# A change to a kernel

A Trainium2 kernel in raw Bass. Each change is traced through the code before it is run; then its result is given, and at the end why.

## The inputs

From the reference program:

~~~python
D_MODEL = 1024
BATCH = 1
SEQ = 512
DEPTH = 2
GRID_W = 64
N_MIXERS = 2
NA_HEADS = 16
NA_HEAD_DIM = D_MODEL // NA_HEADS
NA_KH = 8
NA_KW = 16
DA_HEADS = 8
DA_HEAD_DIM = D_MODEL // (2 * DA_HEADS)
Q_BLOCK = 128
T5_BUCKETS = 32
T5_MAX_DIST = 128
D_FF = 2816
CONV_WIDTH = 3
PLE_DIM = 256
N_NORMS = 5
N_A_LAYERS = (DEPTH + 1) // 2
N_B_LAYERS = DEPTH // 2
EPS = 1e-6
DEPTH_2 = 1
CHUNK = 64
HEAD_DIM = 64
N_MIX_HEADS = D_MODEL // HEAD_DIM
MLA_HEADS = N_MIX_HEADS // 4
RWKV_HEADS = (N_MIX_HEADS - MLA_HEADS) // 2
GDN_HEADS = N_MIX_HEADS - MLA_HEADS - RWKV_HEADS
RWKV_WIDTH = RWKV_HEADS * HEAD_DIM
MLA_WIDTH = MLA_HEADS * HEAD_DIM
GDN_WIDTH = GDN_HEADS * HEAD_DIM
MIX_WIDTH = RWKV_WIDTH + MLA_WIDTH + GDN_WIDTH
RWKV_DECAY_LORA = 64
RWKV_ICLR_LORA = 64
RWKV_GATE_LORA = 128
RWKV_GN_EPS = 64e-5
MLA_NOPE_DIM = 64
MLA_ROPE_DIM = 32
MLA_QK_DIM = MLA_NOPE_DIM + MLA_ROPE_DIM
MLA_V_DIM = HEAD_DIM
MLA_Q_LORA = 256
MLA_KV_LORA = 128
ROPE_BASE = 10000.0
def setup_inputs(seed=0):
    out = dict(first_inputs(seed))
    for name, value in second_inputs(seed + 1).items():
        if name != "x":
            out[name + "_2"] = value
    return out
def setup_inputs(seed=0):
    import zlib
    import numpy as np
    out = dict(_drawn_inputs(seed))
    spreads = {}
    factors = {'t5_table': 3.665,
     'ffn_conv_b': 3.503,
     'rwkv_w2_2': 8.0,
     'rwkv_a0_2': 8.0,
     'rwkv_k_k_2': 2.976,
     'rwkv_k_a_2': 2.774,
     'rwkv_gn_g_2': 8.0,
     'rwkv_gn_b_2': 53.357,
     'mla_q_norm_g_2': 8.0,
     'mla_w_uq_2': 2.777,
     'mla_kv_norm_g_2': 8.0,
     'mla_q_qk_g_2': 8.0,
     'mla_k_qk_g_2': 8.0,
     'gdn_o_norm_g_2': 7.171,
     'ln_ffn_g_2': 4.636,
     'rwkv_r_k_2': 2.807}
    for name, (base, spread) in spreads.items():
        noise = np.random.default_rng([zlib.crc32(name.encode()), seed]).standard_normal(out[name].shape)
        drawn = base * np.exp(spread * noise) if base else spread * noise
        out[name] = jnp.asarray(drawn.astype(out[name].dtype))
    for name, factor in factors.items():
        out[name] = (out[name] * factor).astype(out[name].dtype)
    return out
~~~

## The kernel

This version passes the check below. Parts that the changes do not touch are left out, as marked.

~~~python
import math
from collections import namedtuple
from contextlib import ExitStack
import numpy as np
import concourse.bass as bass
from concourse import mybir
F32 = mybir.dt.float32
F32R = mybir.dt.float32r
I32 = mybir.dt.int32
ALU = mybir.AluOpType
ACT = mybir.ActivationFunctionType
AX = mybir.AxisListType
LN_EXP = "natural_log_exp_and_others"
P = 128
S = 512
TT = S // P
# ... lines 17 to 33 left out
CHUNK = 64
NCH = S // CHUNK
MIX_T = 3
MLA_HEADS, MLA_QK, MLA_NOPE, MLA_ROPE = 4, 96, 64, 32
# ... lines 38 to 71 left out
def constants():
# ... lines 73 to 85 left out
    for lv in range(6):
# ... lines 87 to 98 left out
    pair = np.zeros((P, 3, P), np.float32)
# ... lines 100 to 107 left out
def mla_constants():
# ... lines 109 to 118 left out
    half = MLA_ROPE // 2
# ... lines 120 to 129 left out
class Program:
    def __init__(self, nc, ctx, dram):
        self.nc, self.dram = nc, dram
        self.sb = lambda name, shape, dt=F32: ctx.enter_context(nc.sbuf_tensor(name, shape, dt))
# ... lines 134 to 136 left out
        self.H = self.sb("H", [P, DT, S])
# ... lines 138 to 148 left out
    def c(self, name, rows=slice(0, P)):
        at, n = CONSTS[name]
        return self.const[rows, at:at + n]
    def p(self, name, j=0, rows=slice(0, P)):
        return self.par[rows, PARAMS[name] + j:PARAMS[name] + j + 1]
    def refill(self, sp, n, after=0):
# ... lines 155 to 167 left out
class Stage:
# ... lines 169 to 186 left out
    def ps(self, name, shape):
# ... lines 188 to 573 left out
def neighborhood(k, st, sp_, banks, sb, rhs, out):
# ... lines 575 to 587 left out
    t_ps = banks[:, 5:7, :].rearrange("p h (n q) -> p (h n) q", q=P)
# ... lines 589 to 596 left out
    def slot(t, h):
        return 2 * (t % 2) + h
    def half(h):
        return slice(64 * h, 64 * h + 64)
# ... lines 601 to 728 left out
    def vector(dve):
# ... lines 730 to 779 left out
        for j in range(DT):
            dve.wait_ge(sp_.rhs_rounded, j + 1)
            dve.scalar_tensor_tensor(out=sp_.lo(rhs[j]), in0=k.X[:, j, :], scalar=k.p("g00", j), in1=sp_.hi(rhs[j]).bitcast(F32),
                                     op0=ALU.mult, op1=ALU.subtract).then_inc(sp_.rhs_split, 1)
# ... lines 784 to 819 left out
    def scalar(act):
        def round_ahead(tile):
            sp_.round_chunk(act, 0, AT[tile] + SLOTS)
        def exponentials(t):
            for h in range(2):
                act.wait_ge(maxed, 2 * t + h + 1)
                for b in range(NB):
                    act.activation(e[:, slot(t, h), b, :], e[:, slot(t, h), b, :], ACT.Exp, bias=nmax[:, slot(t, h), b:b + 1],
                                   accum_out=tot[:, slot(t, h), b:b + 1]).then_inc(exped, 1)
        def weights_out(t, h):
# ... lines 830 to 832 left out
            act.activation(et[:, h, :, :], t_ps[:, :, :], ACT.Copy).then_inc(t_free, 1)
        def values_out(t):
# ... lines 835 to 837 left out
            act.activation(vt[:, :, :], t_ps[:, :, :], ACT.Copy).then_inc(t_free, 1)
# ... lines 839 to 889 left out
def differential(k, st, sp_, banks, sb, rhs, out, at, rhs_at):
# ... lines 891 to 908 left out
    heads = sb("heads", [P, 2, S])
# ... lines 910 to 914 left out
    t_ps = banks[:, 5, :].rearrange("p (t s) -> p t s", s=P)
# ... lines 916 to 935 left out
    def half(m):
        return slice(64 * m, 64 * m + 64)
# ... lines 938 to 1059 left out
    def vector(dve):
# ... lines 1061 to 1076 left out
        def split_qk(c):
            kind, h = ORDER[c]
            if kind < 2:
                dve.wait_ge(qk_rounded, ROUNDED.index(c) + 1)
                dve.tensor_tensor(lo[kind][:, h % 2, :], (qb, kb)[kind][:, h % 2, :], hi[:, 2 * kind + h % 2, :].bitcast(F32), ALU.subtract).then_inc(qk_split, 1)
# ... lines 1082 to 1110 left out
        def heads_lo(h):
            dve.wait_ge(out_rounded, h + 1)
            dve.tensor_tensor(sp_.lo(out[h]), heads[:, h % 2, :], sp_.hi(out[h]).bitcast(F32), ALU.subtract).then_inc(out_split, 1)
# ... lines 1114 to 1148 left out
    def scalar(act):
# ... lines 1150 to 1158 left out
        def weights_out(n):
# ... lines 1160 to 1162 left out
            act.activation(wt[:, n % LAG_O, :, :], t_ps, ACT.Copy).then_inc(t_free, 1)
        def values_out(h):
# ... lines 1165 to 1167 left out
            act.activation(vt[:, :, :], t_ps, ACT.Copy).then_inc(t_free, 1)
# ... lines 1169 to 1176 left out
        def head_out(h):
# ... lines 1178 to 1181 left out
            act.activation(heads[:, h % 2, :], o_ps, ACT.Copy).then_inc(o_out, 1)
            act.wait_ge(o_out, h + 1)
            act.activation(sq[:, h % 2, :], heads[:, h % 2, :], ACT.Square).then_inc(squared, 1)
        def round_head(h):
            act.wait_ge(normed, h + 1)
            act.activation(sp_.hi(out[h]), heads[:, h % 2, :], ACT.Copy).then_inc(out_rounded, 1)
# ... lines 1188 to 1232 left out
    def lo_x(dve, j):
        dve.wait_ge(sp_.rhs_rounded, rhs_at + j + 1)
        dve.scalar_tensor_tensor(out=sp_.lo(rhs[j]), in0=k.X[:, j, :], scalar=k.p("g10", j), in1=sp_.hi(rhs[j]).bitcast(F32),
                                 op0=ALU.mult, op1=ALU.subtract).then_inc(sp_.rhs_split, 1)
# ... lines 1237 to 1242 left out
def layer_tail(k, st, sp_, banks, pt, sb, layer, wo_slot, one, two, att, nxt):
# ... lines 1244 to 1281 left out
    def slot(norm, j):
# ... lines 1283 to 1290 left out
    def tensor(pe):
        def weights(c):
            pe.wait_ge(k.chunk_split, g0 + c + 1)
        def wo(pe, j, first, end):
# ... lines 1295 to 1298 left out
            for b in range(first, end):
                mm = sp_.multiply(pe, banks[:, j % 4, :], WO + j, b, wo_slot[b], b == 0, b == DT - 1)
                if j == DT - 1 and b == 3:
                    for pair in range(3):
                        pe.wait_ge(s["wo_gathered"], pair + 1)
# ... lines 1304 to 1375 left out
        for pair in range(2):
            pe.wait_ge(s["out_gathered"], pair + 1)
# ... lines 1378 to 1382 left out
        for pair in range(2, 4):
            pe.wait_ge(s["out_gathered"], pair + 1)
# ... lines 1385 to 1407 left out
    def scalar(act):
# ... lines 1409 to 1422 left out
        def normed(norm, j):
            act.wait_ge(s["added"], DT * norm + j + 1)
            act.activation(sp_.hi(slot(norm, j)), k.X[:, j, :], ACT.Copy, scale=k.p(gains[norm][1], j)).then_inc(sp_.rhs_rounded, 1)
# ... lines 1426 to 1488 left out
    def vector(dve):
        def split_embedding(at, n):
            for b in range(PLE_T):
                dve.wait_ge(s["pt_rounded"], n + b + 1)
                dve.tensor_tensor(sp_.lo(at[b]), pt[:, b, :], sp_.hi(at[b]).bitcast(F32),
                                  ALU.subtract).then_inc(s["pt_split"], 1)
        def lo(norm, j):
            dve.wait_ge(sp_.rhs_rounded, RHS + (DT if norm == 0 else 2 * DT + FT) + j + 1)
            dve.scalar_tensor_tensor(out=sp_.lo(slot(norm, j)), in0=k.X[:, j, :], scalar=k.p(gains[norm][1], j),
                                     in1=sp_.hi(slot(norm, j)).bitcast(F32), op0=ALU.mult,
                                     op1=ALU.subtract).then_inc(sp_.rhs_split, 1)
# ... lines 1500 to 1545 left out
        def gather(pair):
            dve.wait_ge(s["out_squared"], 2 * pair + 2)
            dve.tensor_tensor(k.H[:, 2 * pair, :], k.H[:, 2 * pair, :], k.H[:, 2 * pair + 1, :], ALU.add).then_inc(s["out_gathered"], 1)
# ... lines 1549 to 1586 left out
def layers(k):
    with Stage(k, "l") as st:
# ... lines 1589 to 1597 left out
        def under(prefix, ctx):
            return lambda name, shape, dt=F32: ctx.enter_context(k.nc.sbuf_tensor(f"{prefix}_{name}", shape, dt))
# ... lines 1600 to 1641 left out
def mixer_inputs(k, pi, kr, bi, ki, pc, rows2, cols):
    order = in2_order()
    shifted = [c for c in range(IN_T) if order[c] not in (MISC, G_GATE, G_GATE + 1, G_GATE + 2, M_Q, M_Q + 1, M_KV)]
    with Stage(k, "in2") as st:
# ... lines 1646 to 1673 left out
        with k.nc.Block() as block:
# ... lines 1675 to 1678 left out
            def _(pe):
# ... lines 1680 to 1687 left out
                def key_sums(i):
                    pe.wait_ge(s["kk_squared"], i + 1)
                    pe.wait_ge(s["ln_done"], i) if i else pe.wait_ge(s["gates"], 2 * MIX_T)
                    pe.matmul(bank_a, k.c("heads"), sq, start=True, stop=True).then_inc(s["ss_done"], 1)
                def bonus_sums(i):
# ... lines 1693 to 1695 left out
                    pe.matmul(bank_c, k.c("heads"), pi[:, R_K + i, :], start=True, stop=True).then_inc(s["bs_done"], 1)
# ... lines 1697 to 1702 left out
                def delta_sums(n):
# ... lines 1704 to 1708 left out
                    pe.matmul(side[:, n % 2, :], k.c("heads"), sqs[n % 3], start=True, stop=True).then_inc(s["g_ss_done"], 1)
# ... lines 1710 to 1846 left out
            def _(dve):
# ... lines 1848 to 1873 left out
                def decays(i):
# ... lines 1875 to 1880 left out
                    dve.tensor_tensor(ld, cw, ld, ALU.subtract).then_inc(s["cum"], 1)
# ... lines 1882 to 1905 left out
                def decay_sums():
# ... lines 1907 to 1914 left out
                    dve.tensor_tensor(gl.rearrange("p (c l) -> p c l", l=CHUNK),
                                      g3[:, :, CHUNK - 1:CHUNK].broadcast_to([6, NCH, CHUNK]), g3, ALU.subtract).then_inc(s["gl_done"], 1)
# ... lines 1917 to 1950 left out
                dve.wait_ge(s["bank_free"], IN_T)
        k.g += IN_T
def chunk_operators(k, pi, bi, kr, ki, mt, n0, pc, el, rows, cols):
    U8 = 2 * TT
    LV = 5
    HALF = TT * CHUNK
# ... lines 1957 to 1963 stand in the diff
        wu = st.sb("wu", [P, U8, P])
        di = st.sb("di", [P, NCH, CHUNK])
        akr = st.sb("akr", [P, 2, U8, 2, CHUNK])
        v_tok = st.sb("v_tok", [P, 2, TT, P])
        b_tok = st.sb("b_tok", [P, TT, P])
        ki_tok = st.sb("ki_tok", [P, TT, P])
# ... lines 1970 to 1980 stand in the diff
        DIAG = ((0, 0), (1, 1)), ((0, 1), (1, 0))
        def delta(i):
            return i >= MIX_T
        def bank(i, n):
            if i == 0 and n < 6:
                n = (n + 4) % 6
# ... lines 1987 to 1994 left out
            return el[:, i - MIX_T, :] if delta(i) else pc[:, i, :]
        def b_of(i):
            return v_tok[:, i % 2, :, :] if delta(i) else b_tok[:, :, :]
        def tiles(x):
            return x.rearrange("p (t s) -> p t s", s=P)
        def units(bk):
# ... lines 2001 to 2006 stand in the diff
            return mask.unsqueeze(1).broadcast_to([P, n, CHUNK])
        def level(lv):
            return k.c("levels")[:, lv * CHUNK:(lv + 1) * CHUNK]
        def chunk_of(t, c):
            return slice(t * P + c * CHUNK, t * P + c * CHUNK + CHUNK)
        with k.nc.Block() as block:
            @block.tensor
            def _(pe):
                def turn(src, bk, done):
                    for t in range(TT):
                        mm = pe.transpose(units(bk)[:, t, :], src(t), k.c("ident"))
                    mm.then_inc(s[done], 1)
                def by_keys(lhs, rhs, banks, cols):
                    for t in range(TT):
                        for pair in DIAG:
                            for h, c in pair:
                                mm = pe.matmul(ps[half(c), banks[h], t * cols:(t + 1) * cols], lhs(h, t, c), rhs(h, t, c), start=True, stop=True)
                    return mm
                def setup_rows(i):
# ... lines 2026 to 2028 left out
                    elif i == MIX_T + 1:
                        pe.wait_ge(s["ar_out"], 2 * MIX_T + 2)
                    else:
                        pe.wait_ge(s["a_out"], 2 * i)
                    pe.matmul(ps[:, bank(i, 0), :], bb, rows[1][64:70, :], start=True, stop=True).then_inc(s["bb_done"], 1)
                    if i < MIX_T + 2:
                        pe.wait_ge(s["key_out"], (3, 5)[i - MIX_T])
                    else:
                        pe.wait_ge(s["ar_out"], 2 * i - 1)
                    pe.matmul(ps[:, bank(i, 1), :], bb, rows[2][64:70, :], start=True, stop=True).then_inc(s["bb_done"], 1)
                def setup_tokens(i):
                    if delta(i):
# ... lines 2041 to 2043 left out
                        else:
                            pe.wait_ge(s["ar_out"], 2 * i)
# ... lines 2046 to 2055 left out
                    else:
                        if i == 0:
                            pe.wait_ge(s["a_out"], 2)
# ... lines 2059 to 2063 left out
                        if i == 0:
                            pe.wait_ge(s["ar_out"], 1)
# ... lines 2066 to 2068 left out
                def setup_a(i):
# ... lines 2070 to 2080 left out
                    by_keys(lambda h, t, c: kr[half(h), i % MIX_T, t, 0, c * CHUNK:(c + 1) * CHUNK],
                            lambda h, t, c: keys(i)[half(h), chunk_of(t, c)], (bank(i, n), bank(i, n + 1)), CHUNK).then_inc(s["a_ps"], 1)
                def setup_ar(i):
# ... lines 2084 to 2089 left out
                    pe.wait_ge(s["a_out"], 2 * i + 1)
                    by_keys(lambda h, t, c: keys(i)[half(h), chunk_of(t, c)],
                            lambda h, t, c: kr[half(h), i % MIX_T, t, :, c * CHUNK:(c + 1) * CHUNK], (bank(i, n), bank(i, n + 1)), P).then_inc(s["ar_ps"], 1)
                def setup_akr(i):
                    if i:
                        pe.wait_ge(s["a_out"], 2 * i + 2)
                        pe.wait_ge(s["ar_out"], 2 * i + 1)
                    else:
                        pe.wait_ge(s["ar_out"], 2)
                        pe.wait_ge(s["tok_out"], 1)
                    by_keys(lambda h, t, c: ki[half(h), i, chunk_of(t, c)],
                            lambda h, t, c: kr[half(h), i, t, :, c * CHUNK:(c + 1) * CHUNK], (bank(i, 6), bank(i, 7)), P).then_inc(s["akr_ps"], 1)
                def setup_x1(i):
                    pe.wait_ge(s["ar_out"], 2 * i + 2)
# ... lines 2104 to 2106 left out
                    for u in range(U8):
                        h, t = divmod(u, TT)
                        for c in range(2):
                            mm = pe.matmul(compact(bank(i, 8))[half(c), u, :], akr[half(c), i % 2, u, 0, :], v_tok[half(c), i % 2, t, half(h)],
                                           start=True, stop=True)
                    mm.then_inc(s["x1_ps"], 1)
                def setup_keys(i):
# ... lines 2114 to 2116 left out
                    else:
                        pe.wait_ge(s["a_out"], 2 * (i + 1) + 2)
                    turn(lambda t: keys(i)[:, t * P:t * P + P], key_bank(i, 0), "keys_turned")
                    pe.wait_ge(s["scaled"], 2 * i + 2)
                    if i == 2:
                        pe.wait_ge(s["ar_out"], 2 * (i + 1) + 1)
                    turn(lambda t: ki[:, i, t * P:t * P + P], key_bank(i, 1), "keys_turned")
                def finish_wu(i):
                    pe.wait_ge(s["u_out"], LV * (i + 1))
                    if not delta(i):
                        pe.wait_ge(s["x1_out"], i + 1)
                    if i:
                        pe.wait_ge(s["yn_out"], 2 * i)
                    for t in range(TT):
# ... lines 2131 to 2137 stand in the diff
                    for t in range(TT):
                        for pair in DIAG:
                            for c, h in pair:
                                pe.matmul(ps[half(h), F0 + c, t * CHUNK:(t + 1) * CHUNK], wu[half(c), TT * h + t, 0:64], ar[half(c), i % 2, TT * h + t, 1, :],
                                          start=True, stop=True)
                    if not delta(i):
                        pe.wait_ge(s["key_out"], 2 * i + 1)
                    for t in range(TT):
                        for pair in DIAG:
                            for c, h in pair:
                                mm = pe.matmul(ps[half(h), F0 + c, HALF + t * 64:HALF + (t + 1) * 64], wu[half(c), TT * h + t, 0:64],
                                               b_of(i)[half(c), t, half(h)], start=True, stop=True)
                    mm.then_inc(s["qm_ps"], 1)
                def finish_yn(i):
# ... lines 2152 to 2155 left out
                    for t in range(TT):
                        for pair in DIAG:
                            if not delta(i):
                                for c, h in pair:
                                    pe.matmul(ps[half(h), F0 + c, t * CHUNK:(t + 1) * CHUNK], v_tok[half(c), i % 2, t, half(h)], akr[half(c), i % 2, TT * h + t, 1, :],
                                              start=True, stop=False)
                            for c, h in pair:
                                pe.matmul(ps[half(h), F0 + c, t * CHUNK:(t + 1) * CHUNK], wu[half(c), TT * h + t, 64:128], ar[half(c), i % 2, TT * h + t, 1, :],
                                          start=delta(i), stop=True)
                    for t in range(TT):
                        for pair in DIAG:
                            if not delta(i):
                                for c, h in pair:
                                    pe.matmul(ps[half(h), F0 + c, HALF + t * 64:HALF + (t + 1) * 64], ki_tok[half(c), t, half(h)], v_tok[half(c), i % 2, t, half(h)],
                                              start=True, stop=False)
                            for c, h in pair:
# ... lines 2172 to 2211 stand in the diff
                    else:
                        setup_akr(0)
                    invert_p(i, 0)
                    if i:
                        finish_qm(i - 1)
                    else:
# ... lines 2218 to 2239 stand in the diff
                    invert_p(i, 4)
                    if not delta(i):
                        setup_keys(i)
                finish_wu(PAIRS - 1)
                finish_qm(PAIRS - 1)
                finish_yn(PAIRS - 1)
            @block.scalar
            def _(act):
# ... lines 2248 to 2250 left out
                def tokens(i):
# ... lines 2252 to 2256 left out
                    if i >= 2:
                        act.wait_ge(s["wu_ps"], i - 1)
                    act.wait_ge(s["turned"], 2 * i + 1)
                    act.activation(kx[:, i % 2, :, 0:64].rearrange("p (h t) d -> p t h d", h=2),
                                   units(bank(i, 0)).rearrange("p t (h d) -> p t h d", h=2), ACT.Copy).then_inc(s["tok_out"], 1)
# ... lines 2262 to 2264 left out
                    act.activation(v_tok[:, i % 2, :, :], units(bank(i, 1)), ACT.Copy).then_inc(s["tok_out"], 1)
                def x1(i):
                    act.wait_ge(s["x1_ps"], i + 1)
                    act.activation(kx[:, i % 2, :, 64:128], compact(bank(i, 8)), ACT.Copy).then_inc(s["x1_out"], 1)
                def keys_out(i):
# ... lines 2270 to 2272 left out
                    act.activation(b_of(i), units(key_bank(i, 0)), ACT.Copy).then_inc(s["key_out"], 1)
                    act.wait_ge(s["keys_turned"], 2 * i + 2)
                    act.activation(ki_tok[:, :, :], units(key_bank(i, 1)), ACT.Copy).then_inc(s["key_out"], 1)
                def wu_out(i):
                    act.wait_ge(s["wu_ps"], i + 1)
                    if i:
                        act.wait_ge(s["yn_ps"], i)
                    both = ps[:, F0:F1 + 1, :].rearrange("p h (t d) -> p (h t) d", d=P)
                    if delta(i):
                        act.activation(wu[:, :, 64:128], both[:, :, 64:128], ACT.Copy).then_inc(s["wu_out"], 1)
                        act.activation(wu[:, :, 0:64], both[:, :, 0:64], ACT.Copy, scale=-1.0).then_inc(s["wu_out"], 1)
                    else:
                        act.activation(wu[:, 0:TT, :], both[:, 0:TT, :], ACT.Copy, scale=-1.0).then_inc(s["wu_out"], 1)
                        act.activation(wu[:, TT:U8, :], both[:, TT:U8, :], ACT.Copy, scale=-1.0).then_inc(s["wu_out"], 1)
                def yn_out(i):
                    act.wait_ge(s["yn_ps"], i + 1)
                    two = ps[:, F0:F1 + 1, :]
                    act.activation(values(i).rearrange("p (t c l) -> p c t l", c=2, l=CHUNK),
                                   two[:, :, 0:HALF].rearrange("p c (t l) -> p c t l", l=CHUNK), ACT.Copy).then_inc(s["yn_out"], 1)
                    act.activation(n0[:, i, :, :].rearrange("p (t c) d -> p c t d", c=2),
                                   two[:, :, HALF:S].rearrange("p c (t d) -> p c t d", d=64), ACT.Copy).then_inc(s["yn_out"], 1)
                def xt_out(i, lv):
                    n = LV * i + lv
# ... lines 2296 to 2303 stand in the diff
                    nxt = i + 1 < PAIRS
                    xt_out(i, 0)
                    if i:
                        wu_out(i - 1)
                    else:
                        x1(0)
                    if nxt and delta(i + 1):
                        queries(i + 1)
                    xt_out(i, 1)
# ... lines 2313 to 2316 left out
                    xt_out(i, 2)
                    xt_out(i, 3)
                    xt_out(i, 4)
# ... lines 2320 to 2323 left out
                wu_out(PAIRS - 1)
                yn_out(PAIRS - 1)
            @block.gpsimd
            def _(pool):
                def diagonal(i):
# ... lines 2329 to 2332 left out
                    pool.tensor_tensor(di[:, :, :], k.c("ident2").unsqueeze(1).broadcast_to([P, NCH, CHUNK]),
                                       end(i).unsqueeze(2).broadcast_to([P, NCH, CHUNK]), ALU.mult).then_inc(s["di_done"], 1)
                def decay_masks(i):
                    pool.wait_ge(s["exped"], 2 * (i - MIX_T) + 2)
                    pool.tensor_tensor(dec[:, :, :], dec[:, :, :], over(k.c("strict_low")), ALU.mult).then_inc(s["dmask"], 1)
                    pool.tensor_tensor(dect[:, :, :], dect[:, :, :], over(k.c("incl_up")), ALU.mult).then_inc(s["dmask"], 1)
# ... lines 2339 to 2345 left out
                def mask(i, lv):
                    n = LV * i + lv
                    if n:
                        pool.wait_ge(s["xt_ps"], n)
                    if lv == 0:
                        pool.wait_ge(s["a_out"], 2 * i + 2)
                    pool.tensor_tensor(M, A[i % 2], over(level(lv + 1)), ALU.mult).then_inc(s["masked"], 1)
# ... lines 2353 to 2370 left out
            def _(dve):
# ... lines 2372 to 2374 left out
                def delta_rows(i):
                    n = i - MIX_T
                    dve.wait_ge(s["bb_done"], 2 * n + 1)
                    dve.tensor_tensor(kr[:, n, :, 0, :], tiles(keys(i)), tiles(ps[:, bank(i, 0), :]), ALU.mult).then_inc(s["kb_out"], 1)
                    dve.wait_ge(s["bb_done"], 2 * n + 2)
                    dve.wait_ge(s["keys_turned"], 2 * n + 2)
                    dve.tensor_tensor(ki[:, n, :], pi[:, G_Q + n, :], ps[:, bank(i, 1), :], ALU.mult).then_inc(s["rows_out"], 1)
                    dve.tensor_copy(end(i), ps[:, bank(i, 1), CHUNK - 1:S:CHUNK]).then_inc(s["rows_out"], 1)
                def tokens(i):
# ... lines 2384 to 2387 left out
                    if n:
                        dve.wait_ge(s["a_out"], 2 * i)
                    dve.tensor_tensor(dec.rearrange("p (h t) l -> p h t l", h=2), row, spread(i, 0), ALU.subtract).then_inc(s["dif_done"], 1)
                    dve.wait_ge(s["dif_done"], n + 1)
                    if n:
                        dve.wait_ge(s["ar_out"], 2 * i)
# ... lines 2394 to 2396 left out
                    dve.wait_ge(s["wu_ps"], i - 1)
# ... lines 2398 to 2401 left out
                    dve.tensor_tensor(b_of(i).rearrange("p t (h d) -> p h t d", h=2), units(bank(i, 4)).rearrange("p t (h d) -> p h t d", h=2),
                                      spread(i, 3), ALU.mult).then_inc(s["cols_out"], 1)
                def a_out(i):
# ... lines 2405 to 2408 left out
                    if i >= 2:
                        dve.wait_ge(s["masked"], LV * (i - 1))
                    for h in range(2):
                        c = slice(TT * h, TT * h + TT)
                        dve.tensor_tensor(A[i % 2][:, c, :], ps[:, bank(i, n + h), 0:HALF].rearrange("p (t m) -> p t m", m=CHUNK),
                                          dec[:, c, :] if delta(i) else over(k.c("strict_low"), TT), ALU.mult).then_inc(s["a_out"], 1)
                def with_mask(i, src, dst, mask, done):
                    for h in range(2):
                        dve.tensor_tensor(dst[:, i % 2, TT * h:TT * h + TT, :, :], units(src[h]).rearrange("p t (k l) -> p t k l", k=2),
                                          mask.rearrange("p (k l) -> p k l", k=2).unsqueeze(1).broadcast_to([P, TT, 2, CHUNK]),
                                          ALU.mult).then_inc(s[done], 1)
                def ar_out(i):
# ... lines 2421 to 2423 left out
                    if delta(i):
                        dve.wait_ge(s["dmask"], 2 * (i - MIX_T) + 2)
                        for h in range(2):
                            c = slice(TT * h, TT * h + TT)
                            dve.tensor_tensor(ar[:, i % 2, c, :, :], units(bank(i, 7 + h)).rearrange("p t (k l) -> p t k l", k=2),
                                              dect[:, c, :].unsqueeze(2).broadcast_to([P, TT, 2, CHUNK]), ALU.mult).then_inc(s["ar_out"], 1)
                    else:
                        with_mask(i, (bank(i, 4), bank(i, 5)), ar, k.c("up0"), "ar_out")
                def akr_out(i):
                    dve.wait_ge(s["akr_ps"], i + 1)
                    if i >= 2:
# ... lines 2435 to 2463 stand in the diff
                        dve.wait_ge(s["scaled"], 2 * i + 2)
                        dve.wait_ge(s["keys_turned"], 2 * i + 1)
                    two = ps[:, F0:F1 + 1, :]
                    if delta(i):
                        dve.wait_ge(s["rows_out"], 2 * (i - MIX_T) + 1)
                        queries = ki[:, i - MIX_T, :].rearrange("p (t c l) -> p t c l", c=2, l=CHUNK)
                    else:
                        queries = kr[:, i, :, 1, :].rearrange("p t (c l) -> p t c l", c=2)
                    dve.tensor_tensor(keys(i).rearrange("p (t c l) -> p t c l", c=2, l=CHUNK),
                                      two[:, :, 0:HALF].rearrange("p c (t l) -> p t c l", l=CHUNK), queries, ALU.add).then_inc(s["q_out"], 1)
                    dve.wait_ge(s["di_done"], i + 1)
                    dve.tensor_tensor(mt[:, i, :, :].rearrange("p (t c) d -> p t c d", c=2),
                                      two[:, :, HALF:S].rearrange("p c (t d) -> p t c d", d=64),
                                      di[:, :, :].rearrange("p (t c) d -> p t c d", c=2), ALU.add).then_inc(s["mt_out"], 1)
                a_out(0)
                ar_out(0)
# ... lines 2480 to 2503 stand in the diff
                qm_out(PAIRS - 1)
                dve.wait_ge(s["mt_out"], PAIRS)
class Latent:
    def __init__(self, pi, bi, ki, kr, ms):
        flat = kr[:, :, :, :, :].rearrange("p a b c d -> p (a b c d)")
        self.uq = flat[:, 0:768].rearrange("p (b m) -> p b m", b=2)
# ... lines 2510 to 2521 left out
    def c(self, name, rows=slice(0, P)):
        at, n = MLA_CONSTS[name]
        return self.mc[rows, at:at + n]
def recurrence(k, mt, n0, qt, y0, pi, la):
# ... lines 2526 to 2528 left out
    with Stage(k, "rec") as st:
        state = st.sb("state", [P, NCH, NP, CHUNK])
        s_ps = st.ps("s_ps", [P, 2, S])
        y_ps = st.ps("y_ps", [P, 2, S])
        ready, stepped, y_done, added = (st.sem(n) for n in ("ready", "stepped", "y_done", "added"))
        loaded, weights_loaded, squared, scaled, silued, gq_done, trig, chain, sin_done, summed = (st.sem(n) for n in (
            "loaded", "weights_loaded", "squared", "scaled", "silued", "gq_done", "trig", "chain", "sin_done", "summed"))
# ... lines 2536 to 2639 left out
def mixer_tail(k, pi, y, la):
    with Stage(k, "mt") as st:
# ... lines 2642 to 2661 left out
        s_ps, t_ps, o_ps = a[:, 0:2, :], a[:, 2:4, :], ms[:, 1:3, :]
# ... lines 2663 to 2669 left out
        with k.nc.Block() as block:
# ... lines 2671 to 2674 left out
            def _(pe):
                def var(w):
# ... lines 2677 to 2679 left out
                    pe.matmul(sc(w), k.c("heads"), sq[order[w]], start=True, stop=True).then_inc(s["var_done"], 1)
                def up(u):
                    pe.wait_ge(s["a_out"], u - 2)
# ... lines 2683 to 2688 left out
                def key_rope(u):
                    pe.wait_ge(s["a_out"], u - 2)
                    pe.matmul(va(u), la.c("rep" if u == 8 else "rot_rep", r32), misc, start=True, stop=True).then_inc(s["a_ps"], 1)
                def query_rope():
                    pe.wait_ge(s["a_out"], 8)
# ... lines 2694 to 2713 left out
                def out_a(m, part):
                    if part == 0:
                        if m >= 2:
                            pe.wait_ge(s["added"], m - 1)
                        else:
                            pe.wait_ge(s["a_out"], 11)
# ... lines 2720 to 2780 left out
                for n in range(MIX_T):
                    if n == 2:
                        pe.wait_ge(s["lat_ln"], 1)
                    pe.matmul(va(n), k.c("heads"), y[n], start=True, stop=True).then_inc(s["a_ps"], 1)
# ... lines 2785 to 2829 left out
            def _(act):
                def ln(w):
# ... lines 2832 to 2838 left out
                    if w == 6:
                        act.wait_ge(s["a_out"], 6)
                    elif w == 9:
                        act.wait_ge(s["a_out"], 8)
# ... lines 2843 to 2847 left out
                def head_square(n):
                    src = (q + key[0:2] + [misc])[n]
                    dst = nsq[n] if n < 5 else nsq[5][r32, :]
                    if n < 5:
                        act.wait_ge(s["a_out"], 3 + n + 1)
# ... lines 2853 to 2899 left out
                for w in range(3, 6):
                    act.wait_ge(s["a_out"], w - 2)
# ... lines 2902 to 2946 left out
            def _(dve):
                link = linker(dve, s["inverted"])
                def evacuate(u):
                    dve.wait_ge(s["a_ps"], u + 1)
                    dst = (q + key)[u - 3]
                    dve.tensor_tensor(dst, va(u), la.rs_q if u < 6 else la.rs_kv, ALU.mult).then_inc(s["a_out"], 1)
# ... lines 2953 to 2976 left out
                def strongest(n):
# ... lines 2978 to 2980 left out
                    dve.tensor_tensor(own, own, k.c("mla_mask").unsqueeze(1).broadcast_to([P, 2, P]), ALU.add).then_inc(s["masked"], 1)
                    dve.wait_ge(s["masked"], n + 1)
# ... lines 2983 to 2998 left out
                for n in range(MIX_T):
                    dve.wait_ge(s["a_ps"], n + 1)
                    dve.scalar_tensor_tensor(out=y[n], in0=va(n), scalar=-1.0 / 64, in1=y[n], op0=ALU.mult, op1=ALU.add).then_inc(s["a_out"], 1)
# ... lines 3002 to 3014 left out
                dve.scalar_tensor_tensor(out=t2[:, 0, :], in0=va(8), scalar=k.p("k_qk", 1), in1=cs, op0=ALU.mult, op1=ALU.mult).then_inc(s["a_out"], 1)
                dve.wait_ge(s["a_ps"], 10)
                dve.tensor_tensor(t2[:, 1, :], va(9), sn, ALU.mult).then_inc(s["a_out"], 1)
                dve.wait_ge(s["a_out"], 10)
# ... lines 3019 to 3024 left out
                dve.tensor_tensor(t2[:, 1, :], va(10), sn, ALU.mult).then_inc(s["a_out"], 1)
                dve.wait_ge(s["a_out"], 11)
# ... lines 3027 to 3041 left out
                for n in range(2 * TT):
# ... lines 3043 to 3052 left out
                    if n == TT + 1:
                        dve.wait_ge(sp_.rhs_rounded, 7)
                        dve.tensor_tensor(sp_.r_lo[:, 3, :], o_ps[:, 0, :], sp_.r_hi[:, 3, :].bitcast(F32), ALU.subtract).then_inc(sp_.rhs_split, 1)
                dve.wait_ge(sp_.rhs_rounded, 8)
                dve.tensor_tensor(sp_.r_lo[:, 4, :], o_ps[:, 1, :], sp_.r_hi[:, 4, :].bitcast(F32), ALU.subtract).then_inc(sp_.rhs_split, 1)
# ... lines 3058 to 3123 left out
def lay_out(i):
# ... lines 3125 to 3185 left out
    half = T5_BUCKETS // 2
# ... lines 3187 to 3214 left out
~~~

## The check

Each version is built for the chip and then run in the instruction-level simulator with its race detector on. The run must end, and the outputs must be finite and agree with the reference within bounds. A version can fail by a data race, a semaphore race, a deadlock, NaN or inf, wrong values, a read of memory that it has not written, or a refusal by the build. The simulator fills memory that was never written with NaN and refuses most reads of bytes that still belong to an earlier tile.

## Change 1, to the kernel above

~~~diff
--- before.py
+++ after.py
@@ -1957,7 +1957,8 @@
     PAIRS = 2 * MIX_T
     with Stage(k, "ops") as st:
         slot = [k.H[:, j, :].rearrange("p (u m) -> p u m", m=CHUNK) for j in range(8)]
-        A, T, U = slot[0:2], slot[2:4], slot[4:6]
+        A, T = slot[0:2], slot[2:4]
+        U = [k.H[:, j, :].rearrange("p (t h m) -> p h t m", h=2, m=CHUNK) for j in (4, 5)]
         XT, M = slot[6], slot[7]
         ar = st.sb("ar", [P, 2, U8, 2, CHUNK])
         kx = st.sb("kx", [P, 2, U8, P])
@@ -1970,11 +1971,11 @@
         decays = akr[:, 1, :, :, :].rearrange("p u k l -> p (u k) l")
         dec, dect = decays[:, 0:U8, :], decays[:, U8:2 * U8, :]
         ps = st.ps("ps", [P, 8, S])
-        XT_B, P_B, PT_B = 0, 1, 2
+        TURN_B = 2
         SETUP = (3, 4, 7)
         F0, F1 = 5, 6
         names = ("turned", "tok_out", "keys_turned", "key_out", "a_ps", "a_out", "ar_ps", "ar_out", "akr_ps", "akr_out", "x1_ps", "x1_out", "masked",
-                 "t_init", "u_init", "chain", "xt_ps", "xt_out", "p_ps", "t_out", "pt_ps", "u_out", "wu_ps", "wu_out", "qm_ps",
+                 "u_init", "chain", "xt_ps", "xt_out", "t_ps", "t_out", "pt_ps", "u_out", "wu_ps", "wu_out", "qm_ps",
                  "q_out", "mt_out", "yn_ps", "yn_out", "row_ps", "dif_done", "clamped", "exped", "dmask", "scaled", "di_done",
                  "bb_done", "kb_out", "rows_out", "queries_out", "cols_out")
         s = {n: st.sem(n) for n in names}
@@ -2001,6 +2002,16 @@
             return ps[:, bk, :].rearrange("p (t s) -> p t s", s=P)
         def compact(bk):
             return ps[:, bk, :].rearrange("p (u m) -> p u m", m=CHUNK)
+        def xt_ps(c, t):
+            return ps[:, c, t * CHUNK:(t + 1) * CHUNK]
+        def pt_ps(h, t):
+            return ps[:, h, HALF + t * CHUNK:HALF + (t + 1) * CHUNK]
+        def all_xt():
+            return ps[:, 0:2, 0:HALF]
+        def all_pt():
+            return ps[:, 0:2, HALF:S].rearrange("p h (t m) -> p h t m", m=CHUNK)
+        def heads(x):
+            return x.rearrange("p (h t) m -> p h t m", h=2)
         def half(h):
             return slice(64 * h, 64 * h + 64)
         def over(mask, n=U8):
@@ -2131,7 +2142,7 @@
                         for h in range(2):
                             u = TT * h + t
                             for c in range(2):
-                                mm = pe.matmul(units(F0 + h)[half(c), t, :], U[i % 2][half(c), u, :], kx[half(c), i % 2, u, :], start=True, stop=True)
+                                mm = pe.matmul(units(F0 + h)[half(c), t, :], U[i % 2][half(c), h, t, :], kx[half(c), i % 2, u, :], start=True, stop=True)
                     mm.then_inc(s["wu_ps"], 1)
                 def finish_qm(i):
                     pe.wait_ge(s["wu_out"], 2 * i + 2)
@@ -2172,40 +2183,44 @@
                                 mm = pe.matmul(ps[half(h), F0 + c, HALF + t * 64:HALF + (t + 1) * 64], b_of(i)[half(c), t, half(h)], wu[half(c), TT * h + t, 64:128],
                                                start=delta(i), stop=True)
                     mm.then_inc(s["yn_ps"], 1)
-                def invert_x(i, lv):
+                def turn_u(i, lv):
                     n = LV * i + lv
-                    pe.wait_ge(s["masked"], n + 1)
                     if lv:
                         pe.wait_ge(s["u_out"], n)
                     else:
                         pe.wait_ge(s["u_init"], i + 1)
-                        if i:
-                            pe.wait_ge(s["xt_out"], n)
-                    for u in range(U8):
-                        for c in range(2):
-                            mm = pe.matmul(compact(XT_B)[half(c), u, :], M[half(c), u, :], U[i % 2][half(c), u, :], start=True, stop=True)
+                    if n:
+                        pe.wait_ge(s["t_out"], n)
+                    for t in range(TT):
+                        mm = pe.transpose(units(TURN_B)[:, t, :], U[i % 2][:, :, t, :].rearrange("p h m -> p (h m)"), k.c("ident"))
+                    mm.then_inc(s["t_ps"], 1)
+                def invert_x(i, lv):
+                    n = LV * i + lv
+                    pe.wait_ge(s["masked"], n + 1)
+                    if n:
+                        pe.wait_ge(s["u_out"], n)
+                    if lv == 0:
+                        pe.wait_ge(s["u_init"], i + 1)
+                    for t in range(TT):
+                        for pair in DIAG:
+                            for c, h in pair:
+                                mm = pe.matmul(xt_ps(c, t)[half(h)], M[half(c), TT * h + t, :], U[i % 2][half(c), h, t, :], start=True, stop=True)
                     mm.then_inc(s["xt_ps"], 1)
                 def invert_p(i, lv):
                     n = LV * i + lv
                     pe.wait_ge(s["xt_out"], n + 1)
-                    if lv:
-                        pe.wait_ge(s["t_out"], 4 * i + lv)
-                    else:
-                        pe.wait_ge(s["t_init"], i + 1)
-                    for u in range(U8):
-                        for c in range(2):
-                            mm = pe.matmul(compact(PT_B)[half(c), u, :], T[i % 2][half(c), u, :], XT[half(c), u, :], start=True, stop=True)
+                    pe.wait_ge(s["t_out"], n + 1)
+                    for t in range(TT):
+                        for pair in DIAG:
+                            for c, h in pair:
+                                mm = pe.matmul(pt_ps(h, t)[half(c)], T[i % 2][half(h), 2 * t + c, :], XT[half(h), TT * c + t, :], start=True, stop=True)
                     mm.then_inc(s["pt_ps"], 1)
-                    if lv < LV - 1:
-                        for u in range(U8):
-                            for c in range(2):
-                                mm = pe.matmul(compact(P_B)[half(c), u, :], XT[half(c), u, :], T[i % 2][half(c), u, :], start=True, stop=True)
-                        mm.then_inc(s["p_ps"], 1)
                 setup_a(0)
                 setup_ar(0)
                 setup_tokens(0)
                 for i in range(PAIRS):
                     nxt = i + 1 < PAIRS
+                    turn_u(i, 0)
                     invert_x(i, 0)
                     if i:
                         finish_wu(i - 1)
@@ -2218,22 +2233,26 @@
                         setup_x1(0)
                     if nxt and delta(i + 1):
                         setup_rows(i + 1)
+                    turn_u(i, 1)
                     invert_x(i, 1)
                     if i:
                         finish_yn(i - 1)
                     invert_p(i, 1)
                     if nxt:
                         setup_tokens(i + 1)
+                    turn_u(i, 2)
                     invert_x(i, 2)
                     if nxt:
                         setup_a(i + 1)
                     invert_p(i, 2)
                     if nxt:
                         setup_ar(i + 1)
+                    turn_u(i, 3)
                     invert_x(i, 3)
                     if nxt and not delta(i + 1):
                         setup_akr(i + 1)
                     invert_p(i, 3)
+                    turn_u(i, 4)
                     invert_x(i, 4)
                     if nxt and not delta(i + 1):
                         setup_x1(i + 1)
@@ -2296,8 +2315,7 @@
                     act.wait_ge(s["xt_ps"], n + 1)
                     if n:
                         act.wait_ge(s["pt_ps"], n)
-                        act.wait_ge(s["p_ps"], 4 * i + lv)
-                    act.activation(XT, compact(XT_B), ACT.Copy).then_inc(s["xt_out"], 1)
+                    act.activation(XT.rearrange("p (c t) m -> p c (t m)", c=2), all_xt(), ACT.Copy).then_inc(s["xt_out"], 1)
                 act.preload_act_table_set(LN_EXP)
                 tokens(0)
                 for i in range(PAIRS):
@@ -2435,29 +2453,26 @@
                         dve.wait_ge(s["yn_ps"], i - 1)
                     with_mask(i, (bank(i, 6), bank(i, 7)), akr, k.c("up1"), "akr_out")
                 def init(i):
-                    dve.wait_ge(s["a_out"], 2 * i + 2)
+                    dve.wait_ge(s["ar_out"], 2 * i + 2)
                     if i >= 2:
                         dve.wait_ge(s["wu_ps"], i - 1)
-                        dve.wait_ge(s["pt_ps"], LV * (i - 1))
-                    dve.tensor_tensor(T[i % 2], A[i % 2], over(level(0)), ALU.mult).then_inc(s["chain"], 1)
-                    dve.wait_ge(s["ar_out"], 2 * i + 2)
+                        dve.wait_ge(s["t_ps"], LV * (i - 1))
+                    u0, eye = heads(ar[:, i % 2, :, 0, :]), heads(over(k.c("ident2")))
                     if delta(i):
-                        dve.tensor_tensor(U[i % 2], ar[:, i % 2, :, 0, :], over(k.c("up0")[:, 0:CHUNK]), ALU.mult).then_inc(s["chain"], 1)
-                    chained = i + max(i - MIX_T, 0)
-                    dve.wait_ge(s["chain"], chained + 1)
-                    dve.tensor_tensor(T[i % 2], over(k.c("ident2")), T[i % 2], ALU.subtract).then_inc(s["t_init"], 1)
-                    if delta(i):
-                        dve.wait_ge(s["chain"], chained + 2)
-                    dve.tensor_tensor(U[i % 2], over(k.c("ident2")), U[i % 2] if delta(i) else ar[:, i % 2, :, 0, :], ALU.subtract).then_inc(s["u_init"], 1)
+                        dve.tensor_tensor(U[i % 2], u0, heads(over(k.c("up0")[:, 0:CHUNK])), ALU.mult).then_inc(s["chain"], 1)
+                        dve.wait_ge(s["chain"], i - MIX_T + 1)
+                    dve.tensor_tensor(U[i % 2], eye, U[i % 2] if delta(i) else u0, ALU.subtract).then_inc(s["u_init"], 1)
+                def turned_out(i, lv):
+                    n = LV * i + lv
+                    dve.wait_ge(s["t_ps"], n + 1)
+                    if n:
+                        dve.wait_ge(s["pt_ps"], n)
+                    dve.tensor_copy(T[i % 2], compact(TURN_B)).then_inc(s["t_out"], 1)
                 def update(i, lv):
                     n = LV * i + lv
                     dve.wait_ge(s["pt_ps"], n + 1)
                     dve.wait_ge(s["u_out"], n) if lv else dve.wait_ge(s["u_init"], i + 1)
-                    dve.tensor_tensor(U[i % 2], U[i % 2], compact(PT_B), ALU.subtract).then_inc(s["u_out"], 1)
-                    if lv < LV - 1:
-                        dve.wait_ge(s["p_ps"], 4 * i + lv + 1)
-                        dve.wait_ge(s["t_out"], 4 * i + lv) if lv else dve.wait_ge(s["t_init"], i + 1)
-                        dve.tensor_tensor(T[i % 2], T[i % 2], compact(P_B), ALU.subtract).then_inc(s["t_out"], 1)
+                    dve.tensor_tensor(U[i % 2], U[i % 2], all_pt(), ALU.subtract).then_inc(s["u_out"], 1)
                 def qm_out(i):
                     dve.wait_ge(s["qm_ps"], i + 1)
                     if not delta(i):
@@ -2480,24 +2495,29 @@
                 init(0)
                 for i in range(PAIRS):
                     nxt = i + 1 < PAIRS
+                    turned_out(i, 0)
                     if i == 0:
                         akr_out(0)
                     update(i, 0)
+                    turned_out(i, 1)
                     if i:
                         qm_out(i - 1)
                     if nxt and delta(i + 1):
                         delta_rows(i + 1)
                     update(i, 1)
+                    turned_out(i, 2)
                     if nxt and delta(i + 1):
                         tokens(i + 1)
                     if nxt:
                         a_out(i + 1)
                     update(i, 2)
+                    turned_out(i, 3)
                     if nxt:
                         ar_out(i + 1)
                         if not delta(i + 1):
                             akr_out(i + 1)
                     update(i, 3)
+                    turned_out(i, 4)
                     if nxt:
                         init(i + 1)
                     update(i, 4)
~~~

### Trace

1. Hunks in diff order.
 - `U` becomes a `p h t m` view of H slots 4 and 5, stored in `(t h m)` order.
 - `XT_B, P_B, PT_B` go and `TURN_B = 2` arrives. Semaphores `t_init` and `p_ps` go; `t_ps` arrives.
 - New views: `xt_ps`/`all_xt` (banks 0-1, columns 0-255), `pt_ps`/`all_pt` (banks 0-1, columns 256-511), `heads`.
 - `finish_wu` indexes `U[...][half(c), h, t, :]`.
 - PE: new `turn_u` transposes U into bank 2; `invert_x` and `invert_p` get new layouts; the P product goes.
 - PE main loop: five `turn_u` calls per pair.
 - ACT: `xt_out` loses its `p_ps` wait and copies two banks.
 - DVE: `init` no longer builds T; `turned_out` copies bank 2 to T; `update` only updates U.
 - DVE main loop: five `turned_out` calls per pair.

2. Layout of U and T. For fixed t, `U[:, :, t, :]` has strides 64 and 1, so `p h m -> p (h m)` merges into 128 contiguous columns. Partitions are (c, l). The transpose puts (h, m) on partitions and c*64+l on columns of `units(TURN_B)[:, t, :]`. `compact(TURN_B)` then numbers units u = 2t+c, and `invert_p` reads `T[i % 2][half(h), 2 * t + c, :]`. For h=1, t=3, c=0 that is partitions 64-127, unit 6, which is bank columns 384-447, equal to t*128+c*64. The indices agree.

3. Do the two products keep their meaning? `invert_x` contracts over `half(c)` and writes `xt_ps(c, t)[half(h)]`, that is M^T U for unit (h,t,c), in bank c. `xt_out` stores bank c, block t at XT unit 4c+t, and `invert_p` reads `XT[half(h), TT * c + t, :]`. Its lhsT is U^T, so the result is U·XT. The old code used T^T·XT with T = U^T, the same thing. The output `pt_ps(h, t)[half(c)]` matches `U` under `all_pt()` as [p, h, t, m], with c on partitions. `finish_wu` reads U by the same (h, t). Dropping the level-0 T build loses nothing, because T is now the transpose of U, whose start I − U0 is unchanged. The values agree.

4. PE tiling. The Trainium skill's PSUM page warns that different row tiles must not write one bank × quadrant at once. In `invert_x` row half c always goes to bank c; in `invert_p` row half h always goes to bank h. Banks 0 and 1 each see one row tile in the inversion. The column half is the output's partition half, as the tile position requires. Every matmul has `start=True, stop=True`, so clearing written bits in a bank that also holds the other product's columns harms no open accumulation; only bits are cleared, not data.

5. Bank 0-1 sharing between engines. Can PE write while ACT or DVE reads the other half-bank? `invert_p(n)` waits `xt_out` n+1, so ACT has finished reading. `update(n)` waits `pt_ps` n+1. The next PE writer is `invert_x(n+1)`, which waits `pe.wait_ge(s["u_out"], n)` with its own n, that is, update n has finished. At i=1, lv=0 the value is 5, the update of (0,4). The dropped `xt_out` wait is covered through `u_out` ← `pt_ps` ← `xt_out`. At n=0, `masked` 1 needs `a_out` 2, and `u_init` 1 follows `ar_out` 2. Closed by those waits.

6. Bank 2. `turn_u(n)` waits `t_out` n, so the earlier copy has finished. `turned_out(n)` waits `t_ps` n+1. For n=0, `bank` shifts index 4 to (4+4)%6 = 2; `u_init` 1 comes after `ar_out` 2. The rest of `bank` is left out; `SETUP = (3, 4, 7)` names the setup banks.

7. SBUF hazards. `turned_out(n)` overwrites T after `pt_ps` n, when `invert_p(n-1)` has read it; `invert_p(n)` waits `t_out` n+1. `xt_out` overwrites XT after `pt_ps` n. `update(n)` overwrites U after `pt_ps` n+1. Those PE readers precede it: `turn_u(n)` and `invert_x(n)` come earlier on the queue, and matmuls complete in program order on the tensor engine page. `init(i)` for i≥2 overwrites U of pair i-2; `wu_ps` i-1 is incremented by `finish_wu(i-2)`, the last reader. The pool's `mask` still waits `xt_ps` n before rewriting M.

8. Chain counts. Only delta pairs 3, 4, 5 now increment `chain`, to 1, 2, 3, and wait i-2 = 1, 2, 3. `update` at lv 0 waits `u_init` i+1. The same-engine read-after-writes on U are all semaphore-guarded, as the Vector page's DRAIN warning demands.

9. Deadlock, first trip. PE: `turn_u(0,0)` (u_init 1), `invert_x(0,0)`, `setup_akr(0)`, `invert_p(0,0)`. DVE: `turned_out(0,0)`, `akr_out(0)`, `update(0,0)`, then `turned_out(0,1)`, which needs `turn_u(0,1)` after `setup_x1(0)`. That needs `akr_out` and `u_out` 1 from DVE, both already earlier there. No cycle.

10. Deadlock, middle trip i=2, next pair 3 delta. `turned_out(2,1)` sits before `qm_out(1)` and `delta_rows(3)`. PE ahead of `turn_u(2,1)` has `finish_qm(1)`, which waits `wu_out` and `key_out` from ACT, and `setup_rows(3)`, whose printed wait is `key_out` 3; its first wait is left out. Neither printed wait needs the later DVE work. `finish_yn(1)`, which may need `q_out`, follows `turn_u(2,1)`. `turned_out(2,2)` sits before DVE `tokens(3)`; PE ahead has `setup_tokens(3)`, with part of its waits left out. Its printed delta wait is `ar_out` 2i, already met in pair 2's setup, and the bank-4 operand there needs at most `delta_rows`. `setup_a(3)`, which needs `tokens`, follows `turn_u(2,2)`.

11. Later levels. `turned_out(2,3)` needs `turn_u(2,3)`, behind `setup_ar(3)`, whose printed wait `a_out` 7 is met by `a_out(3)` before `update(2,2)`. `turned_out(2,4)` follows `invert_p(2,3)` directly. `init(3)` waits `wu_ps` 2 and `t_ps` 10, both long past. Last trip i=5: `turned_out(5,4)` waits `t_ps` 30 and `pt_ps` 29, both produced. No cycle appears in the printed lines.

12. Operand legality. `heads(over(...))` splits a zero-step dimension into two zero steps. `init` operands have three free dims, as `with_mask` already uses. `all_pt()` is the single PSUM input of its VectorE instruction. The transpose is fp32 into a 128-column PSUM slice. Old names vanish from every printed line; left-out lines cannot be checked.

13. Weighing. No fault was found. The riskiest access is `invert_x` writing banks 0-1, which also hold the `pt` half read by DVE; `pe.wait_ge(s["u_out"], n)` closes it. The residual risk is a left-out wait in `setup_tokens` or `setup_rows` meeting the earlier `turned_out`. The forecast is that the version should pass.

Verdict before the run: it passes the check (chance of passing: 84 in 100).

### Result

The version passed the check. It also gave the right result on a Trainium2 chip.

## Why change 1 passed

A near version failed with a data race:

~~~text
PsumBankConflict: PSUM bank conflict (core 0): DVE READ(ops_ps) and the earlier PE WRITE(ops_ps) both use PSUM bank 0, partitions 0-31, and nothing orders them: the earlier instruction is PE instruction #7116 and engine DVE is only synchronized with PE instructions through #7103.
Prior Instruction I-11000 :  PE Matmult out=[dt.float32@ops_ps_set+64:[[4096, 64], [1, 64]]] in=[dt.float32@H_set+2688:[[4096, 64], [1, 64]], dt.float32@H_set+3648:[[4096, 64], [1, 64]]] start_tensor_calc=True stop_tensor_calc=True tile_size=(64, 64) tile_position=(0, 0) 
[cut]
~~~

From that version to this one:

~~~diff
--- before.py
+++ after.py
@@ -2198,10 +2198,8 @@
                     n = LV * i + lv
                     pe.wait_ge(s["masked"], n + 1)
-                    if lv:
+                    if n:
                         pe.wait_ge(s["u_out"], n)
-                    else:
+                    if lv == 0:
                         pe.wait_ge(s["u_init"], i + 1)
-                        if i:
-                            pe.wait_ge(s["xt_out"], n)
                     for t in range(TT):
                         for pair in DIAG:
@@ -2223,6 +2221,6 @@
                 for i in range(PAIRS):
                     nxt = i + 1 < PAIRS
+                    turn_u(i, 0)
                     invert_x(i, 0)
-                    turn_u(i, 0)
                     if i:
                         finish_wu(i - 1)
@@ -2236,6 +2234,6 @@
                     if nxt and delta(i + 1):
                         setup_rows(i + 1)
+                    turn_u(i, 1)
                     invert_x(i, 1)
-                    turn_u(i, 1)
                     if i:
                         finish_yn(i - 1)
@@ -2243,6 +2241,6 @@
                     if nxt:
                         setup_tokens(i + 1)
+                    turn_u(i, 2)
                     invert_x(i, 2)
-                    turn_u(i, 2)
                     if nxt:
                         setup_a(i + 1)
@@ -2250,11 +2248,11 @@
                     if nxt:
                         setup_ar(i + 1)
+                    turn_u(i, 3)
                     invert_x(i, 3)
-                    turn_u(i, 3)
                     if nxt and not delta(i + 1):
                         setup_akr(i + 1)
                     invert_p(i, 3)
+                    turn_u(i, 4)
                     invert_x(i, 4)
-                    turn_u(i, 4)
                     if nxt and not delta(i + 1):
                         setup_x1(i + 1)
~~~

The riskiest spot is the start of a pair. `xt_ps` and `pt_ps` now share banks 0 and 1, so `invert_x(i, 0)` writes banks that DVE's `update(i-1, 4)` reads through `all_pt()`. DVE runs `init(i)` before that update, so `u_init` i+1 does not cover it. `if n: pe.wait_ge(s["u_out"], n)` does: at i=1 it asks for 5, the update of (0,4).

The near version waited for `u_out` only when `lv` was nonzero. At level 0 it had `u_init` and `xt_out`, which covers ACT's read of the same columns but not DVE's read of the other half-bank.

The message's matmul writes bank 0, columns 64-127, from slot 5 (2688 = 5*512+128) and M (3648 = 7*512+64): `invert_x` for odd i, t=1, c=h=0. The DVE reader is not named; likely `update(i-1, 4)`. From #7103, eight `setup_keys` transposes and four t=0 matmuls lead to #7116 at level 0.

Swapping `turn_u` and `invert_x` adds no such order. The kernel before the change kept `XT_B` and `PT_B` in separate banks, 0 and 2.

The rule is the PSUM page's: two engines must not touch one bank and quadrant at once, even at different columns; the message applies it.

The trace in hindsight. Step 5 decided it: `u_out` 5 at i=1 closes the shared-bank access, and step 13 ranks it first. Step 11 is false in "`turned_out(2,4)` follows `invert_p(2,3)` directly": `turn_u(2,4)` does so on PE, while `turned_out(2,4)` follows `update(2,3)` on DVE. Its finding is unharmed.

Steps 6, 10 and 12 leaned on left-out lines: the rest of `bank`, the first wait of `setup_rows(3)`, part of `setup_tokens(3)`, and old names in unseen code. In step 10, "needs at most `delta_rows`" was a guess. The passing run settles the deadlock, build and value doubts for this input; the correct chip run shows the right result there.

To carry over. When two products are packed into one PSUM bank, check that each new write waits for every engine reading the other columns, especially at the first level of the next outer trip, where an initialisation semaphore may be raised before the last update of the previous trip.
